# Two-layer transformer: FFNs around a delta-rule, differential and stick-breaking attention mixer

A Trainium2 kernel in Tile, and a series of changes to it. Each change is traced through the code, then its result is given.

For each of two layers the kernel runs an FFN, a mixer and a second FFN on a transposed activation of 1024 × 512, each followed by a residual layer norm. `Stream` loads weight blocks by DMA into `wraw`, ScalarE and VectorE split them into `whi` and `wlo`, and `mm3` accumulates three float32r products into PSUM on TensorE. The mixer computes a chunked gated delta rule for four heads (`prep`, `inverse`, `scan`) and two causal attentions (`diff`, `stick` in `attend`), then projects the results with `w_out`. SBUF pools `const`, `wr`, `ws`, `xp`, `lnp` and `sm` stay open throughout, `ffn` or `mix` with `att` opens beside them, and all eight PSUM banks are shared out among `ps` and the pools of the current stage. Tile derives the waits for data and for slots from tile accesses, and a tile's slot is released only after all of its accessors.

## The inputs

The reference program's inputs, by name, type and shape:

~~~text
x: float32 [1, 512, 1024]
ffn1_w_gu: float32 [2, 1024, 5632]
ffn1_w_down: float32 [2, 2816, 1024]
ffn2_w_gu: float32 [2, 1024, 5632]
ffn2_w_down: float32 [2, 2816, 1024]
ln_g: float32 [2, 3, 1024]
ln_b: float32 [2, 3, 1024]
w_in: float32 [2, 1024, 3592]
conv_w: float32 [2, 4, 1536]
dn_a_log: float32 [2, 4]
dn_dt_bias: float32 [2, 4]
dn_norm_g: float32 [2, 128]
diff_lambda: float32 [2, 4, 32]
diff_norm_g: float32 [2, 64]
sb_norm_g: float32 [2, 64]
w_out: float32 [2, 1024, 1024]
~~~

## The kernel

This version passes the check below.

~~~python
import math
from contextlib import ExitStack
import numpy as np
import concourse.bass as bass
import concourse.tile as tile
from concourse import mybir
F32 = mybir.dt.float32
F32R = mybir.dt.float32r
I32 = mybir.dt.int32
AF = mybir.ActivationFunctionType
ALU = mybir.AluOpType
P = 128
T = 512
D = 1024
KD = D // P
FF = 2816
NJ = FF // P
DEPTH = 2
ALPHA = (2.0 * DEPTH) ** 0.25
LN_EPS = 1e-5
RMS_EPS = 1e-6
CH = 8
PC = 8
HALVES = ((0, 256), (256, 512))
class Ctx:
    pass
class Stream:
    def __init__(self, g, w):
        self.g = g
        self.w = w
        self.at = 0
        self.raw = {}
        self.parts = {}
    def take(self, n):
        a = self.at
        self.at += n
        return a
    def get(self, b, n=1):
        g = self.g
        nc = g.nc
        q = b // PC
        if q not in self.parts:
            c = b // CH
            if c not in self.raw:
                r = g.wr.tile([P, CH * P], F32, name="wraw")
                nc.sync.dma_start(out=r, in_=self.w[c])
                self.raw = {c: r}
            o = (q * PC - c * CH) * P
            r = self.raw[c][:, o:o + PC * P]
            hi = g.ws.tile([P, PC * P], F32R, name="whi")
            lo = g.ws.tile([P, PC * P], F32R, name="wlo")
            nc.scalar.copy(out=hi, in_=r)
            nc.vector.tensor_tensor(out=lo, in0=r, in1=hi.bitcast(F32), op=ALU.subtract)
            self.parts[q] = (hi, lo)
            for old in [k for k in self.parts if k < q - 6]:
                del self.parts[old]
        hi, lo = self.parts[q]
        o = (b - q * PC) * P
        return hi[:, o:o + n * P], lo[:, o:o + n * P]
def mm3(g, out, w, x, first, last):
    nc = g.nc
    whi, wlo = w
    xhi, xlo = x
    nc.tensor.matmul(out=out, lhsT=whi, rhs=xhi, start=first, stop=False)
    nc.tensor.matmul(out=out, lhsT=whi, rhs=xlo, start=False, stop=False)
    nc.tensor.matmul(out=out, lhsT=wlo, rhs=xhi, start=False, stop=last)
def rsqrt(g, pool, out, x, n, tag):
    nc = g.nc
    t = pool.tile([P, n], F32, name=f"{tag}_t")
    nc.vector.tensor_scalar(out=out.bitcast(I32), in0=x.bitcast(I32), scalar1=-0.5, scalar2=float(0x5F3759DF),
                            op0=ALU.mult, op1=ALU.add)
    for _ in range(3):
        nc.vector.tensor_tensor(out=t, in0=out, in1=out, op=ALU.mult)
        nc.vector.scalar_tensor_tensor(out=t, in0=t, scalar=-0.5, in1=x, op0=ALU.mult, op1=ALU.mult)
        nc.vector.scalar_tensor_tensor(out=out, in0=t, scalar=1.5, in1=out, op0=ALU.add, op1=ALU.mult)
class Norm:
    def __init__(self, g, idx, mul, eps):
        self.g = g
        self.idx = idx
        self.mul = mul
        self.eps = eps
        self.t = [None] * KD
    def residual(self, d):
        g = self.g
        xhi, xlo = g.x[d]
        t = g.xp.tile([P, T], F32, name="x")
        g.nc.gpsimd.tensor_tensor(out=t, in0=xhi.bitcast(F32), in1=xlo.bitcast(F32), op=ALU.add)
        self.t[d] = t
    def start(self):
        g = self.g
        self.acc1 = g.lnp.tile([P, T], F32, name="lt")
        self.acc2 = g.lnp.tile([P, T], F32, name="lt")
        self.piv = g.lnp.tile([P, T], F32, name="lt")
    def add(self, d, ps, lo, hi):
        g = self.g
        nc = g.nc
        t = self.t[d]
        r = slice(lo, hi)
        if d == 0:
            nc.vector.scalar_tensor_tensor(out=t, in0=t, scalar=self.mul, in1=ps, op0=ALU.mult, op1=ALU.add)
            pp = g.ps.tile([P, T], F32, name="pa")
            nc.tensor.matmul(out=pp, lhsT=g.ones, rhs=t, start=True, stop=True)
            nc.scalar.mul(out=self.piv, in_=pp, mul=1.0 / P)
            nc.vector.tensor_tensor(out=t, in0=t, in1=self.piv, op=ALU.subtract)
            nc.vector.tensor_copy(out=self.acc1, in_=t)
            nc.scalar.activation(out=self.acc2, in_=t, func=AF.Square)
            return
        if lo == 0:
            nc.vector.scalar_tensor_tensor(out=t, in0=t, scalar=self.mul, in1=self.piv, op0=ALU.mult, op1=ALU.subtract)
        nc.vector.tensor_tensor(out=t[:, r], in0=ps, in1=t[:, r], op=ALU.add)
        sq = g.lnp.tile([P, T], F32, name="lt")
        nc.scalar.activation(out=sq[:, r], in_=t[:, r], func=AF.Square)
        nc.vector.tensor_tensor(out=self.acc1[:, r], in0=self.acc1[:, r], in1=t[:, r], op=ALU.add)
        nc.vector.tensor_tensor(out=self.acc2[:, r], in0=self.acc2[:, r], in1=sq[:, r], op=ALU.add)
    def stats(self, lo, hi):
        g = self.g
        nc = g.nc
        n = (hi - lo) // P
        st = g.ps.tile([P, T], F32, name="pa")
        for i in range(n):
            c = slice(lo + i * P, lo + (i + 1) * P)
            nc.tensor.matmul(out=st[:, 2 * i:2 * i + 2], lhsT=self.acc1[:, c], rhs=g.mean, start=True, stop=True)
            nc.tensor.matmul(out=st[:, 2 * n + 2 * i:2 * n + 2 * i + 2], lhsT=self.acc2[:, c], rhs=g.mean, start=True, stop=True)
        sv = st[:, 0:4 * n].rearrange("p (s i two) -> p s i two", s=2, two=2)
        m = g.sm.tile([P, 2, n], F32, name="ln_m")
        nc.vector.tensor_copy(out=m, in_=sv[:, :, :, 0])
        v = g.sm.tile([P, n], F32, name="ln_v")
        yn = g.sm.tile([P, 2, n], F32, name="ln_yn")
        nc.vector.tensor_tensor(out=v, in0=m[:, 0], in1=m[:, 0], op=ALU.mult)
        nc.vector.scalar_tensor_tensor(out=v, in0=m[:, 1], scalar=self.eps, in1=v, op0=ALU.add, op1=ALU.subtract)
        nc.vector.tensor_scalar(out=v, in0=v, scalar1=self.eps, scalar2=None, op0=ALU.max)
        rsqrt(g, g.sm, yn[:, 0], v, n, "ln_r")
        nc.vector.scalar_tensor_tensor(out=yn[:, 1], in0=m[:, 0], scalar=-1.0, in1=yn[:, 0], op0=ALU.mult, op1=ALU.mult)
        dg = g.lnp.tile([P, 2 * n, P], F32, name="lt")
        ynv = yn.rearrange("p a b -> p (a b)")
        nc.vector.tensor_tensor(out=dg, in0=g.ident.unsqueeze(1).to_broadcast([P, 2 * n, P]),
                                in1=ynv.unsqueeze(2).to_broadcast([P, 2 * n, P]), op=ALU.mult)
        bc = g.ps.tile([P, T], F32, name="pa")
        nc.tensor.matmul(out=bc[:, :2 * n * P], lhsT=g.ones, rhs=dg.rearrange("p a b -> p (a b)"), start=True, stop=True)
        return bc
    def apply(self, bc, lo, hi, final=False):
        g = self.g
        nc = g.nc
        n = hi - lo
        r = slice(lo, hi)
        if lo == 0:
            self.new = [None] * KD
        for d in range(KD):
            t = self.t[d]
            nc.vector.tensor_tensor(out=t[:, r], in0=bc[:, :n], in1=t[:, r], op=ALU.mult)
            nc.vector.tensor_tensor(out=t[:, r], in0=bc[:, n:2 * n], in1=t[:, r], op=ALU.add)
            gi = self.idx * KD + d
            nc.scalar.activation(out=t[:, r], in_=t[:, r], func=AF.Identity, scale=g.lng[:, gi:gi + 1], bias=g.lnb[:, gi:gi + 1])
            if final:
                nc.sync.dma_start(out=g.out[d * P:(d + 1) * P, r], in_=t[:, r])
                continue
            if lo == 0:
                self.new[d] = (g.xp.tile([P, T], F32R, name="x"), g.xp.tile([P, T], F32R, name="x"))
            xhi, xlo = self.new[d]
            nc.scalar.copy(out=xhi[:, r], in_=t[:, r])
            nc.vector.tensor_tensor(out=xlo[:, r], in0=t[:, r], in1=xhi[:, r].bitcast(F32), op=ALU.subtract)
def ffn(g, idx, first, final):
    nc = g.nc
    st = g.st
    with g.tc.tile_pool(name="ffn", bufs=NJ) as fp, \
            g.tc.tile_pool(name="pd", bufs=6, space=bass.MemoryType.PSUM) as g.pd:
        hs = [None] * NJ
        def post(j, pg, pu):
            sg = g.lnp.tile([P, T], F32, name="lt")
            hhi = fp.tile([P, T], F32R, name="hhi")
            hlo = fp.tile([P, T], F32R, name="hlo")
            nc.scalar.activation(out=sg, in_=pg, func=AF.Silu)
            nc.vector.tensor_tensor(out=sg, in0=pu, in1=sg, op=ALU.mult)
            nc.scalar.copy(out=hhi, in_=sg)
            nc.vector.tensor_tensor(out=hlo, in0=sg, in1=hhi.bitcast(F32), op=ALU.subtract)
            hs[j] = (hhi, hlo)
        b0 = st.take(2 * KD * NJ)
        NF = 2
        pgu = [(g.pd.tile([P, T], F32, name="pd"), g.pd.tile([P, T], F32, name="pd")) for _ in range(NF)]
        for lo, hi in HALVES:
            g.ready(lo, hi)
            for k in range(KD):
                for j in range(NF):
                    for part in range(2):
                        mm3(g, pgu[j][part][:, lo:hi], st.get(b0 + (2 * j + part) * KD + k),
                            [v[:, lo:hi] for v in g.x[k]], k == 0, k == KD - 1)
        for j in range(NF):
            post(j, *pgu[j])
        for j in range(NF, NJ):
            pg = g.pd.tile([P, T], F32, name="pd")
            pu = g.pd.tile([P, T], F32, name="pd")
            for part, pt in enumerate((pg, pu)):
                for k in range(KD):
                    mm3(g, pt, st.get(b0 + (2 * j + part) * KD + k), g.x[k], k == 0, k == KD - 1)
            post(j, pg, pu)
        b0 = st.take(KD * NJ)
        def ksum(pt, d, lo, hi):
            for j in range(NJ):
                mm3(g, pt, st.get(b0 + d * NJ + j), [v[:, lo:hi] for v in hs[j]], j == 0, j == NJ - 1)
        nm = Norm(g, idx, 2.0 * ALPHA, 4.0 * LN_EPS)
        for d in range(KD):
            nm.residual(d)
        project_norm(g, nm, ksum, final)
def project_norm(g, nm, ksum, final=False):
    nm.start()
    for d in range(KD - 1):
        pt = g.pd.tile([P, T], F32, name="pd")
        ksum(pt, d, 0, T)
        nm.add(d, pt, 0, T)
    d = KD - 1
    bcs = []
    for lo, hi in HALVES:
        pt = g.pd.tile([P, T], F32, name="pd")
        ksum(pt[:, :hi - lo], d, lo, hi)
        nm.add(d, pt[:, :hi - lo], lo, hi)
        bcs.append(nm.stats(lo, hi))
    if final:
        for bc, (lo, hi) in zip(bcs, HALVES):
            nm.apply(bc, lo, hi, True)
        return
    def ready(lo, hi):
        nm.apply(bcs[0 if lo == 0 else 1], lo, hi)
        g.x = nm.new
    g.ready = ready
NEG = -1.0e30
HEADS = 4
NC = T // P
LEVELS = (1, 2, 4, 8, 16, 32)
def const_masks():
    r = np.arange(P)
    row, col = r[:, None], r[None, :]
    ms = [
        np.where(col >= row, 0.0, NEG),
        np.where(col <= row, 0.0, NEG),
        np.where(col < row, 0.0, NEG),
        (row <= col).astype(np.float64),
    ]
    for m in LEVELS:
        ms.append(((row // (2 * m) == col // (2 * m)) & (row // m % 2 == 0) & (col // m % 2 == 1)).astype(np.float64))
    return np.stack(ms, axis=1).astype(np.float32)
NMASK = 4 + len(LEVELS)
def mid(ap, n):
    return ap.unsqueeze(1).to_broadcast([ap.shape[0], n, ap.shape[1]])
def last(ap, n):
    return ap.unsqueeze(2).to_broadcast([ap.shape[0], ap.shape[1], n])
def proj(g, b0, tile_, pd):
    for k in range(KD):
        mm3(g, pd, g.st.get(b0 + tile_ * KD + k), g.x[k], k == 0, k == KD - 1)
def mixer(g, l):
    nc = g.nc
    st = g.st
    sm = g.sm
    ctx = ExitStack()
    mp = ctx.enter_context(g.tc.tile_pool(name="mix", bufs=4))
    ap_ = ctx.enter_context(g.tc.tile_pool(name="att", bufs=4))
    g.pd = ctx.enter_context(g.tc.tile_pool(name="pd", bufs=2, space=bass.MemoryType.PSUM))
    px_ = ctx.enter_context(g.tc.tile_pool(name="px", bufs=2, space=bass.MemoryType.PSUM))
    py_ = ctx.enter_context(g.tc.tile_pool(name="py", bufs=2, space=bass.MemoryType.PSUM))
    def pd():
        return g.pd.tile([P, T], F32, name="pd")
    def px():
        return px_.tile([P, NC, P], F32, name="px")
    def py():
        return py_.tile([P, T], F32, name="py")
    def pa():
        return g.ps.tile([P, T], F32, name="pa")
    def tmp():
        return g.lnp.tile([P, NC, P], F32, name="lt")
    for half in HALVES:
        g.ready(*half)
    b0 = st.take(17 * KD)
    bank = pa()
    ss = bank[:, 0:64].rearrange("p (w h c two) -> p w h c two", w=2, h=HEADS, c=NC)
    kT, qT, vT, zT = [], [], [], []
    for h in range(HEADS):
        for w, dst in enumerate((kT, qT, vT)):
            i = 3 * h + w
            p = pd()
            proj(g, b0, i, p)
            y = mp.tile([P, T], F32, name="kqv", bufs=12)
            wc = g.conv[:, l, i]
            nc.scalar.mul(out=y, in_=p, mul=wc[:, 3:4])
            for s in (1, 2, 3):
                nc.vector.scalar_tensor_tensor(out=y[:, s:], in0=p[:, :T - s], scalar=wc[:, 3 - s:4 - s], in1=y[:, s:],
                                               op0=ALU.mult, op1=ALU.add)
            nc.scalar.activation(out=y, in_=y, func=AF.Silu)
            dst.append(y)
            if w < 2:
                sq = tmp().rearrange("p c t -> p (c t)")
                nc.scalar.activation(out=sq, in_=y, func=AF.Square)
                for c in range(NC):
                    nc.tensor.matmul(out=ss[:, w, h, c, :], lhsT=sq[:, c * P:(c + 1) * P], rhs=g.ones[:, 0:2],
                                     start=True, stop=True)
    for h in range(HEADS):
        p = pd()
        proj(g, b0, 12 + h, p)
        z = g.xp.tile([P, T], F32, name="x")
        nc.scalar.activation(out=z, in_=p, func=AF.Silu)
        zT.append(z)
    p = pd()
    proj(g, b0, 16, p)
    ba = tmp().rearrange("p c t -> p (c t)")
    nc.scalar.copy(out=ba[0:8], in_=p[0:8])
    gb = pa()
    for c in range(NC):
        nc.tensor.transpose(out=gb[:, c * 8:(c + 1) * 8], in_=ba[0:8, c * P:(c + 1) * P], identity=g.ident[0:8, 0:8])
    gv = gb[:, 0:32].rearrange("p (c x) -> p x c", x=8)
    def small(name, shape=(HEADS, NC)):
        return sm.tile([P] + list(shape), F32, name=name)
    xs = small("xs", (2, HEADS, NC))
    ys = small("ys", (2, HEADS, NC))
    nc.vector.tensor_scalar(out=xs, in0=ss[:, :, :, :, 0], scalar1=RMS_EPS, scalar2=None, op0=ALU.add)
    fl = "p w h c -> p (w h c)"
    rsqrt(g, sm, ys.rearrange(fl), xs.rearrange(fl), 2 * HEADS * NC, "nk")
    rk = ys[:, 0]
    beta = small("beta")
    v = small("gv")
    nc.vector.tensor_scalar(out=beta, in0=gv[:, 0:4], scalar1=-1.0, scalar2=80.0, op0=ALU.mult, op1=ALU.min)
    nc.vector.tensor_tensor(out=v, in0=gv[:, 4:8], in1=last(g.dtb[:, l], NC), op=ALU.add)
    nc.scalar.activation(out=beta, in_=beta, func=AF.Exp)
    nc.vector.tensor_scalar(out=beta, in0=beta, scalar1=1.0, scalar2=None, op0=ALU.add)
    nc.vector.reciprocal(out=beta, in_=beta)
    av = small("gav")
    nc.scalar.activation(out=av, in_=v, func=AF.Abs)
    nc.scalar.activation(out=av, in_=av, func=AF.Exp, scale=-1.0)
    nc.scalar.activation(out=av, in_=av, func=AF.Ln, bias=1.0)
    nc.vector.scalar_tensor_tensor(out=v, in0=v, scalar=0.0, in1=av, op0=ALU.max, op1=ALU.add)
    ea = small("gea", (HEADS,))
    nc.scalar.activation(out=ea, in_=g.alog[:, l], func=AF.Exp)
    nc.vector.scalar_tensor_tensor(out=v, in0=v, scalar=-1.0, in1=last(ea, NC), op0=ALU.mult, op1=ALU.mult)
    cum = pa()
    nG = HEADS * NC
    nc.tensor.matmul(out=cum[:, 0:nG], lhsT=g.mask[:, 3], rhs=v.rearrange("p h c -> p (h c)"), start=True, stop=True)
    nc.tensor.matmul(out=cum[:, nG:2 * nG], lhsT=g.ones, rhs=v.rearrange("p h c -> p (h c)"), start=True, stop=True)
    G = small("G", (2, HEADS, NC))
    nc.vector.tensor_copy(out=G.rearrange(fl), in_=cum[:, 0:2 * nG])
    Gc, Gl = G[:, 0], G[:, 1]
    nG_ = small("negG")
    nc.vector.tensor_scalar(out=nG_, in0=Gc, scalar1=-1.0, scalar2=None, op0=ALU.mult)
    kds = small("kds")
    nc.vector.tensor_tensor(out=kds, in0=Gl, in1=Gc, op=ALU.subtract)
    nc.scalar.activation(out=kds, in_=kds, func=AF.Exp)
    nc.vector.tensor_tensor(out=kds, in0=kds, in1=rk, op=ALU.mult)
    eG = small("eG", (2, HEADS, NC))
    nc.scalar.activation(out=eG, in_=G, func=AF.Exp)
    irk = small("irk")
    nc.vector.tensor_tensor(out=irk, in0=xs[:, 0], in1=rk, op=ALU.mult)
    brk = small("brk")
    nc.vector.tensor_tensor(out=brk, in0=beta, in1=rk, op=ALU.mult)
    s1 = small("s1")
    nc.vector.tensor_tensor(out=s1, in0=brk, in1=rk, op=ALU.mult)
    sq_ = small("sqs")
    nc.vector.tensor_scalar(out=sq_, in0=ys[:, 1], scalar1=float(P) ** -0.5, scalar2=None, op0=ALU.mult)
    sq2 = small("sq2")
    nc.vector.tensor_tensor(out=sq2, in0=sq_, in1=sq_, op=ALU.mult)
    vb, kd, intra, qg, nw, XT = ([None] * HEADS for _ in range(6))
    def ch(c):
        return slice(c * P, (c + 1) * P)
    def prep(h):
        dg = tmp()
        nc.gpsimd.tensor_tensor(out=dg, in0=mid(g.ident, NC), in1=last(Gc[:, h], P), op=ALU.mult)
        pg = px()
        nc.tensor.matmul(out=pg.rearrange("p c t -> p (c t)"), lhsT=g.ones, rhs=dg.rearrange("p c t -> p (c t)"),
                         start=True, stop=True)
        dt = tmp()
        nc.vector.tensor_tensor(out=dt, in0=pg, in1=mid(g.mask[:, 0], NC), op=ALU.add)
        eg = tmp()
        nc.scalar.activation(out=eg, in_=pg, func=AF.Exp)
        for c in range(NC):
            nc.scalar.activation(out=dt[:, c], in_=dt[:, c], func=AF.Exp, bias=nG_[:, h, c:c + 1])
        qg[h] = mp.tile([P, T], F32, name="qg")
        nc.vector.tensor_tensor(out=qg[h], in0=qT[h], in1=eg.rearrange("p c t -> p (c t)"), op=ALU.mult)
        pk, pq = px(), px()
        for c in range(NC):
            nc.tensor.matmul(out=pk[:, c], lhsT=kT[h][:, ch(c)], rhs=kT[h][:, ch(c)], start=True, stop=True)
        for c in range(NC):
            nc.tensor.matmul(out=pq[:, c], lhsT=kT[h][:, ch(c)], rhs=qT[h][:, ch(c)], start=True, stop=True)
        LT = mp.tile([P, NC, P], F32, name="inv", bufs=8)
        for c in range(NC):
            nc.vector.scalar_tensor_tensor(out=LT[:, c], in0=pk[:, c], scalar=s1[:, h, c:c + 1], in1=dt[:, c],
                                           op0=ALU.mult, op1=ALU.mult)
        intra[h] = mp.tile([P, NC, P], F32, name="intra")
        for c in range(NC):
            nc.vector.scalar_tensor_tensor(out=intra[h][:, c], in0=pq[:, c], scalar=rk[:, h, c:c + 1], in1=dt[:, c],
                                           op0=ALU.mult, op1=ALU.mult)
        pn = px()
        for c in range(NC):
            nc.tensor.transpose(out=pn[:, c], in_=kT[h][:, ch(c)], identity=g.ident)
        kb = mp.tile([P, NC, P], F32, name="inv", bufs=8)
        nc.vector.tensor_tensor(out=kb, in0=pn, in1=last(eG[:, 0, h], P), op=ALU.mult)
        kd[h] = mp.tile([P, NC, P], F32, name="kd")
        nc.vector.tensor_tensor(out=kd[h], in0=pn, in1=last(kds[:, h], P), op=ALU.mult)
        pn = px()
        for c in range(NC):
            nc.tensor.transpose(out=pn[:, c], in_=vT[h][:, ch(c)], identity=g.ident)
        vb[h] = mp.tile([P, NC, P], F32, name="vb")
        nc.vector.tensor_tensor(out=vb[h], in0=pn, in1=last(irk[:, h], P), op=ALU.mult)
        return LT, kb
    def inverse(hp, LTs, kbs):
        X, LX = {}, {}
        def flip(h):
            pt = px()
            for c in range(NC):
                nc.tensor.transpose(out=pt[:, c], in_=XT[h][:, c], identity=g.ident)
            nc.scalar.copy(out=X[h], in_=pt)
        for h in hp:
            XT[h] = mp.tile([P, NC, P], F32, name="XT")
            X[h] = mp.tile([P, NC, P], F32, name="inv", bufs=8)
            t = tmp()
            nc.gpsimd.tensor_tensor(out=t, in0=LTs[h], in1=mid(g.mask[:, 4], NC), op=ALU.mult)
            nc.vector.tensor_tensor(out=XT[h], in0=mid(g.ident, NC), in1=t, op=ALU.subtract)
            flip(h)
        for li, m in enumerate(LEVELS[1:]):
            for h in hp:
                LX[h] = tmp()
                nc.gpsimd.tensor_tensor(out=LX[h], in0=LTs[h], in1=mid(g.mask[:, 5 + li], NC), op=ALU.mult)
                pt = px()
                for c in range(NC):
                    nc.tensor.matmul(out=pt[:, c], lhsT=LX[h][:, c], rhs=X[h][:, c], start=True, stop=True)
                Y = mp.tile([P, NC, P], F32, name="inv", bufs=8)
                nc.scalar.copy(out=Y, in_=pt)
                pt = px()
                for c in range(NC):
                    nc.tensor.matmul(out=pt[:, c], lhsT=Y[:, c], rhs=XT[h][:, c], start=True, stop=True)
                nc.vector.tensor_tensor(out=XT[h], in0=XT[h], in1=pt, op=ALU.subtract)
                flip(h)
        for h in hp:
            H = P // 2
            lo, hi = slice(0, H), slice(H, P)
            pt = px()
            for c in range(NC):
                nc.tensor.matmul(out=pt[hi, c, lo], lhsT=LTs[h][lo, c, hi], rhs=X[h][lo, c, lo], start=True, stop=True)
            Y = mp.tile([P, NC, P], F32, name="inv", bufs=8)
            nc.scalar.copy(out=Y[hi, :, lo], in_=pt[hi, :, lo])
            pt = px()
            for c in range(NC):
                nc.tensor.matmul(out=pt[lo, c, hi], lhsT=Y[hi, c, lo], rhs=XT[h][hi, c, hi], start=True, stop=True)
            nc.vector.tensor_tensor(out=XT[h][lo, :, hi], in0=XT[h][lo, :, hi], in1=pt[lo, :, hi], op=ALU.subtract)
            pt = px()
            for c in range(NC):
                nc.tensor.matmul(out=pt[:, c], lhsT=kbs[h][:, c], rhs=XT[h][:, c], start=True, stop=True)
            nw[h] = mp.tile([P, NC, P], F32, name="nw")
            nc.scalar.mul(out=nw[h], in_=pt, mul=-1.0)
    def prep_pair(hp):
        LTs, kbs = {}, {}
        for h in hp:
            LTs[h], kbs[h] = prep(h)
        inverse(hp, LTs, kbs)
    prep_pair((0, 1))
    prep_pair((2, 3))
    b0 = st.take(8 * KD)
    qb, kb_, qa, ka = [], [], [], []
    for i, (dst, sc) in enumerate(((qb, 0.125), (kb_, None), (qa, 32.0 ** -0.5), (ka, None))):
        for j in range(2):
            p = pd()
            proj(g, b0, 2 * i + j, p)
            y = mp.tile([P, T], F32, name="kqv", bufs=12)
            if sc is None:
                nc.vector.tensor_copy(out=y, in_=p)
            else:
                nc.scalar.mul(out=y, in_=p, mul=sc)
            dst.append(y)
    bv = st.take(4 * KD)
    V = []
    pv = [pd(), pd(), py(), py()]
    for k in range(KD):
        xhi, xlo = g.x[k]
        hi, lo = st.get(bv + 4 * k, 4)
        for c in range(NC):
            nc.tensor.matmul(out=pv[c], lhsT=xhi[:, ch(c)], rhs=hi, start=k == 0, stop=False)
            nc.tensor.matmul(out=pv[c], lhsT=xhi[:, ch(c)], rhs=lo, start=False, stop=False)
            nc.tensor.matmul(out=pv[c], lhsT=xlo[:, ch(c)], rhs=hi, start=False, stop=k == KD - 1)
    for c in range(NC):
        y = mp.tile([P, T], F32, name="kqv", bufs=12)
        nc.vector.tensor_copy(out=y, in_=pv[c])
        V.append(y)
    nm = Norm(g, 3 * l + 1, ALPHA, LN_EPS)
    for d in range(KD):
        nm.residual(d)
    oc = [(g.xp.tile([P, T], F32R, name="x"), g.xp.tile([P, T], F32R, name="x")) for _ in range(HEADS)]
    def scan(hp, c, S):
        n = len(hp)
        pv = pa().rearrange("p (h t) -> p h t", t=P)
        for i, h in enumerate(hp):
            nc.tensor.matmul(out=pv[:, i], lhsT=XT[h][:, c], rhs=vb[h][:, c], start=True, stop=c == 0)
            if c:
                nc.tensor.matmul(out=pv[:, i], lhsT=nw[h][:, c], rhs=S[:, i], start=False, stop=True)
        vn = mp.tile([P, n, P], F32, name="vn", bufs=2)
        nc.vector.tensor_tensor(out=vn, in0=pv[:, 0:n], in1=last(brk[:, hp[0]:hp[0] + n, c], P), op=ALU.mult)
        po = pa().rearrange("p (h t) -> p h t", t=P)
        for i, h in enumerate(hp):
            if c:
                nc.tensor.matmul(out=po[:, i], lhsT=qg[h][:, ch(c)], rhs=S[:, i], start=True, stop=False)
            nc.tensor.matmul(out=po[:, i], lhsT=intra[h][:, c], rhs=vn[:, i], start=c == 0, stop=True)
        Sn = None
        if c < NC - 1:
            ps = pa().rearrange("p (h t) -> p h t", t=P)
            for i, h in enumerate(hp):
                nc.tensor.matmul(out=ps[:, i], lhsT=kd[h][:, c], rhs=vn[:, i], start=True, stop=True)
            Sn = mp.tile([P, n, P], F32, name="S", bufs=4)
            if c == 0:
                nc.vector.tensor_copy(out=Sn, in_=ps[:, 0:n])
            else:
                for i, h in enumerate(hp):
                    nc.vector.scalar_tensor_tensor(out=Sn[:, i], in0=S[:, i], scalar=eG[:, 1, h, c:c + 1], in1=ps[:, i],
                                                   op0=ALU.mult, op1=ALU.add)
        o = mp.tile([P, n, P], F32, name="o", bufs=1)
        nc.scalar.copy(out=o, in_=po[:, 0:n])
        sq = mp.tile([P, n, P], F32, name="osq", bufs=1)
        nc.scalar.activation(out=sq, in_=o, func=AF.Square)
        ms = sm.tile([P, n], F32, name="oms")
        f = sm.tile([P, n], F32, name="of")
        hs = slice(hp[0], hp[0] + n)
        nc.vector.tensor_reduce(out=ms, in_=sq, axis=mybir.AxisListType.X, op=ALU.add)
        nc.vector.scalar_tensor_tensor(out=ms, in0=ms, scalar=1.0 / P, in1=sq2[:, hs, c], op0=ALU.mult, op1=ALU.mult)
        nc.vector.tensor_scalar(out=ms, in0=ms, scalar1=RMS_EPS, scalar2=None, op0=ALU.add)
        rsqrt(g, sm, f, ms, n, "orr")
        nc.vector.tensor_tensor(out=f, in0=f, in1=sq_[:, hs, c], op=ALU.mult)
        nc.vector.tensor_tensor(out=o, in0=o, in1=last(f, P), op=ALU.mult)
        pt = pa().rearrange("p (h t) -> p h t", t=P)
        for i in range(n):
            nc.tensor.transpose(out=pt[:, i], in_=o[:, i], identity=g.ident)
        for i, h in enumerate(hp):
            nc.vector.scalar_tensor_tensor(out=o[:, i], in0=pt[:, i], scalar=g.dng[:, l:l + 1], in1=zT[h][:, ch(c)],
                                           op0=ALU.mult, op1=ALU.mult)
            nc.scalar.copy(out=oc[h][0][:, ch(c)], in_=o[:, i])
            nc.vector.tensor_tensor(out=oc[h][1][:, ch(c)], in0=o[:, i], in1=oc[h][0][:, ch(c)].bitcast(F32), op=ALU.subtract)
        return Sn
    S = {}
    for c in range(NC):
        for hp in ((0, 1), (2, 3)):
            S[hp] = scan(hp, c, S.get(hp))
    lv = g.lam[:, l]
    oab = [(mp.tile([P, T], F32R, name="inv", bufs=8), mp.tile([P, T], F32R, name="inv", bufs=8)) for _ in range(4)]
    def attend(qt):
        n = (qt + 1) * P
        dgn = slice(qt * P, n)
        po = pd()
        def values(w, col, h):
            pt = py()
            for k in range(qt + 1):
                nc.tensor.transpose(out=pt[:, ch(k)], in_=w[:, ch(k)], identity=g.ident)
            wT = ap_.tile([P, T], F32, name="at")
            nc.scalar.copy(out=wT[:, 0:n], in_=pt[:, 0:n])
            for k in range(qt + 1):
                nc.tensor.matmul(out=po[:, col:col + 64], lhsT=wT[:, ch(k)], rhs=V[k][:, col:col + 64],
                                 start=k == 0, stop=k == qt)
        def diff(h):
            mx = sm.tile([P, 2], F32, name="mx")
            su = sm.tile([P, 2], F32, name="su")
            pr = []
            for i in range(2):
                r = 64 * (h % 2) + 32 * i
                sc = py()
                nc.tensor.matmul(out=sc[:, 0:n], lhsT=qa[h // 2][r:r + 32, dgn], rhs=ka[h // 2][r:r + 32, 0:n],
                                 start=True, stop=True)
                nc.vector.tensor_tensor(out=sc[:, dgn], in0=sc[:, dgn], in1=g.mask[:, 1], op=ALU.add)
                nc.vector.tensor_reduce(out=mx[:, i:i + 1], in_=sc[:, 0:n], axis=mybir.AxisListType.X, op=ALU.max, negate=True)
                p = ap_.tile([P, T], F32, name="at")
                nc.scalar.activation(out=p[:, 0:n], in_=sc[:, 0:n], func=AF.Exp, bias=mx[:, i:i + 1], accum_out=su[:, i:i + 1])
                pr.append(p)
            nc.vector.reciprocal(out=su, in_=su)
            nc.vector.tensor_tensor(out=su, in0=su, in1=lv, op=ALU.mult)
            p1, p2 = pr
            nc.vector.tensor_scalar(out=p1[:, 0:n], in0=p1[:, 0:n], scalar1=su[:, 0:1], scalar2=None, op0=ALU.mult)
            nc.vector.scalar_tensor_tensor(out=p1[:, 0:n], in0=p2[:, 0:n], scalar=su[:, 1:2], in1=p1[:, 0:n],
                                           op0=ALU.mult, op1=ALU.add)
            values(p1, 64 * h, h)
        def stick(h):
            r = 64 * (h % 2)
            sc = py()
            nc.tensor.matmul(out=sc[:, 0:n], lhsT=qb[h // 2][r:r + 64, dgn], rhs=kb_[h // 2][r:r + 64, 0:n],
                             start=True, stop=True)
            nc.vector.tensor_tensor(out=sc[:, dgn], in0=sc[:, dgn], in1=g.mask[:, 2], op=ALU.add)
            e = ap_.tile([P, T], F32, name="at")
            nc.vector.tensor_scalar(out=e[:, 0:n], in0=sc[:, 0:n], scalar1=30.0, scalar2=None, op0=ALU.min)
            nc.scalar.activation(out=e[:, 0:n], in_=e[:, 0:n], func=AF.Exp)
            nc.scalar.activation(out=e[:, 0:n], in_=e[:, 0:n], func=AF.Ln, bias=1.0)
            nc.vector.tensor_tensor(out=e[:, 0:n], in0=sc[:, 0:n], in1=e[:, 0:n], op=ALU.max)
            cs = ap_.tile([P, T], F32, name="at")
            nc.vector.tensor_tensor_scan(out=cs[:, n - 1::-1] if n == T else cs[:, 0:n][:, ::-1], data0=e[:, 0:n][:, ::-1],
                                         data1=e[:, 0:n][:, ::-1], initial=0.0, op0=ALU.add, op1=ALU.bypass)
            nc.vector.tensor_tensor(out=cs[:, 0:n], in0=sc[:, 0:n], in1=cs[:, 0:n], op=ALU.subtract)
            nc.scalar.activation(out=cs[:, 0:n], in_=cs[:, 0:n], func=AF.Exp)
            values(cs, 256 + 64 * h, h)
        for h in range(HEADS):
            diff(h)
            stick(h)
        o = ap_.tile([P, T], F32, name="at")
        nc.scalar.copy(out=o, in_=po)
        sq = ap_.tile([P, T], F32, name="at")
        nc.scalar.activation(out=sq, in_=o, func=AF.Square)
        ms = sm.tile([P, 8], F32, name="ams")
        f = sm.tile([P, 8], F32, name="af")
        nc.vector.tensor_reduce(out=ms, in_=sq.rearrange("p (h t) -> p h t", t=64), axis=mybir.AxisListType.X, op=ALU.add)
        nc.vector.tensor_scalar(out=ms, in0=ms, scalar1=1.0 / 64, scalar2=RMS_EPS, op0=ALU.mult, op1=ALU.add)
        rsqrt(g, sm, f, ms, 8, "arr")
        ov = o.rearrange("p (h t) -> p h t", t=64)
        nc.vector.tensor_tensor(out=ov, in0=ov, in1=last(f, 64), op=ALU.mult)
        pt = py()
        for k in range(4):
            nc.tensor.transpose(out=pt[:, ch(k)], in_=o[:, ch(k)], identity=g.ident)
        ot = ap_.tile([P, T], F32, name="at")
        nc.scalar.mul(out=ot[:, 0:256], in_=pt[:, 0:256], mul=g.dfg[:, l:l + 1])
        nc.scalar.mul(out=ot[:, 256:512], in_=pt[:, 256:512], mul=g.sbg[:, l:l + 1])
        for k in range(4):
            nc.scalar.copy(out=oab[k][0][:, dgn], in_=ot[:, ch(k)])
            nc.vector.tensor_tensor(out=oab[k][1][:, dgn], in0=ot[:, ch(k)], in1=oab[k][0][:, dgn].bitcast(F32), op=ALU.subtract)
    for qt in range(NC):
        attend(qt)
    bo = st.take(KD * KD)
    os_ = oab + oc
    order = [4, 5, 6, 7, 0, 1, 2, 3]
    def ksum(pt, d, lo, hi):
        for i, k in enumerate(order):
            mm3(g, pt, st.get(bo + d * KD + k), [v_[:, lo:hi] for v_ in os_[k]], i == 0, i == KD - 1)
    project_norm(g, nm, ksum)
    ctx.close()
def program(ctx, tc, a, out, mixer=None):
    g = Ctx()
    g.tc = tc
    g.nc = nc = tc.nc
    g.out = out
    g.a = a
    cp = ctx.enter_context(tc.tile_pool(name="const", bufs=1))
    g.cp = cp
    g.wr = ctx.enter_context(tc.tile_pool(name="wr", bufs=3))
    g.ws = ctx.enter_context(tc.tile_pool(name="ws", bufs=3))
    g.xp = ctx.enter_context(tc.tile_pool(name="xp", bufs=23))
    g.lnp = ctx.enter_context(tc.tile_pool(name="lnp", bufs=5))
    g.sm = ctx.enter_context(tc.tile_pool(name="sm", bufs=2))
    g.ps = ctx.enter_context(tc.tile_pool(name="ps", bufs=2, space=bass.MemoryType.PSUM))
    g.st = Stream(g, a["w"])
    g.ones = cp.tile([P, P], F32, name="ones")
    nc.gpsimd.memset(g.ones, 1.0)
    g.mean = cp.tile([P, 2], F32, name="mean")
    nc.gpsimd.memset(g.mean, 1.0 / D)
    g.ident = cp.tile([P, P], F32, name="ident")
    nc.gpsimd.affine_select(out=g.ident, in_=g.ones, pattern=[[-1, P]], compare_op=ALU.is_equal, fill=0.0,
                            base=0, channel_multiplier=1)
    if mixer:
        g.mask = cp.tile([P, NMASK, P], F32, name="mask")
        nc.scalar.dma_start(out=g.mask, in_=a["mask"])
        for nm in ("conv", "dtb", "alog", "dng", "dfg", "sbg"):
            t = cp.tile(list(a[nm].shape), F32, name=nm)
            nc.scalar.dma_start(out=t, in_=a[nm])
            setattr(g, nm, t)
        for l in range(DEPTH):
            nc.vector.tensor_scalar(out=g.dfg[:, l:l + 1], in0=g.dfg[:, l:l + 1], scalar1=1.0 - (0.8 - 0.6 * math.exp(-0.3 * l)),
                                    scalar2=None, op0=ALU.mult)
        g.lam = cp.tile([P, DEPTH, 2], F32, name="lam")
        with tc.tile_pool(name="lamp", bufs=1) as lp:
            lb = lp.tile([P, DEPTH, 4, 32], F32, name="lamb")
            nc.scalar.dma_start(out=lb, in_=a["lamb"])
            for l in range(DEPTH):
                dv = lb[:, l].rearrange("p (a b) d -> p a b d", b=2)
                lt = lp.tile([P, 2, 32], F32, name="lamt")
                nc.vector.tensor_tensor(out=lt, in0=dv[:, :, 0], in1=dv[:, :, 1], op=ALU.mult)
                le = lp.tile([P, 2], F32, name="lame")
                nc.vector.tensor_reduce(out=le, in_=lt, axis=mybir.AxisListType.X, op=ALU.add)
                nc.scalar.activation(out=le, in_=le, func=AF.Exp)
                lv = g.lam[:, l]
                nc.vector.memset(lv[:, 0:1], 1.0)
                nc.vector.tensor_tensor(out=lv[:, 1:2], in0=le[:, 1:2], in1=le[:, 0:1], op=ALU.subtract)
                nc.vector.tensor_scalar(out=lv[:, 1:2], in0=lv[:, 1:2], scalar1=-(0.8 - 0.6 * math.exp(-0.3 * l)), scalar2=None,
                                        op0=ALU.add)
    nln = DEPTH * 3 * KD
    g.lng = cp.tile([P, nln], F32, name="lng")
    g.lnb = cp.tile([P, nln], F32, name="lnb")
    nc.scalar.dma_start(out=g.lng, in_=a["lng"])
    nc.scalar.dma_start(out=g.lnb, in_=a["lnb"])
    g.x = []
    with tc.tile_pool(name="x0", bufs=KD) as x0:
        for k in range(KD):
            t = x0.tile([P, T], F32, name="x0")
            nc.gpsimd.dma_start(out=t, in_=a["xT"][k * P:(k + 1) * P])
            hi = g.xp.tile([P, T], F32R, name="x")
            lo = g.xp.tile([P, T], F32R, name="x")
            nc.scalar.copy(out=hi, in_=t)
            nc.vector.tensor_tensor(out=lo, in0=t, in1=hi.bitcast(F32), op=ALU.subtract)
            g.x.append((hi, lo))
    g.ready = lambda lo, hi: None
    for l in range(DEPTH):
        ffn(g, 3 * l, l == 0, False)
        if mixer:
            mixer(g, l)
        ffn(g, 3 * l + 2, False, l == DEPTH - 1)
def blocks(w):
    k, n = w.shape
    return w.reshape(k // P, P, n // P, P).transpose(2, 0, 1, 3)
def pack_gu(w):
    b = blocks(w)
    return np.stack([b[:NJ], b[NJ:]], axis=1).reshape(-1, P, P)
def pack(parts):
    w = np.concatenate([p.reshape(-1, P, P) for p in parts], axis=0)
    n = -w.shape[0] % CH
    if n:
        w = np.concatenate([w, np.zeros((n, P, P), w.dtype)], axis=0)
    return np.ascontiguousarray(w.reshape(-1, CH, P, P).transpose(0, 2, 1, 3)).reshape(-1, P, CH * P)
def split_in(w):
    qa, ka, va, qb, kb, vb, c, z, b, a = np.split(w, np.cumsum([256, 256, 256, 256, 256, 256, 1536, 512, 4])[:9].tolist(), axis=1)
    c = blocks(c)
    parts = []
    for h in range(HEADS):
        parts += [c[4 + h], c[h], c[8 + h]]
    ba = np.zeros((D, P), w.dtype)
    ba[:, 0:4] = b
    ba[:, 4:8] = a
    v = np.concatenate([va, vb], axis=1).reshape(KD, P, 4, P).transpose(0, 2, 1, 3)
    return parts + [blocks(z), blocks(ba), blocks(qb), blocks(kb), blocks(qa), blocks(ka), v]
def kernel(**inputs):
    import concourse.bacc as _bacc
    from concourse.bass_utils import run_bass_kernel_spmd as _run
    i = {k: np.asarray(v) for k, v in inputs.items()}
    def every(v):
        return np.ascontiguousarray(np.broadcast_to(v, (P,) + v.shape))
    def cols(v):
        return np.ascontiguousarray(v.reshape(-1, P).T)
    parts = []
    for l in range(DEPTH):
        parts += [pack_gu(i["ffn1_w_gu"][l]), blocks(i["ffn1_w_down"][l])]
        parts += split_in(i["w_in"][l])
        parts += [blocks(i["w_out"][l]), pack_gu(i["ffn2_w_gu"][l]), blocks(i["ffn2_w_down"][l])]
    cw = i["conv_w"].reshape(DEPTH, 4, 3, HEADS, P)[:, :, [1, 0, 2]]
    arrays = {
        "w": pack(parts),
        "xT": np.ascontiguousarray(i["x"][0].T),
        "lng": cols(i["ln_g"]),
        "lnb": cols(i["ln_b"]),
        "conv": np.ascontiguousarray(cw.transpose(4, 0, 3, 2, 1).reshape(P, DEPTH, 12, 4)),
        "dtb": every(i["dn_dt_bias"]),
        "alog": every(i["dn_a_log"]),
        "lamb": every(i["diff_lambda"]),
        "dng": cols(i["dn_norm_g"]),
        "dfg": cols(np.tile(i["diff_norm_g"], (1, 2))),
        "sbg": cols(np.tile(i["sb_norm_g"], (1, 2))),
        "mask": const_masks(),
    }
    nc = _bacc.Bacc("TRN2", target_bir_lowering=False, num_devices=1)
    a = {k: nc.dram_tensor(f"in_{k}", v.shape, F32, kind="ExternalInput").ap() for k, v in arrays.items()}
    out = nc.dram_tensor("out", (D, T), F32, kind="ExternalOutput").ap()
    with tile.TileContext(nc) as tc, ExitStack() as ctx:
        program(ctx, tc, a, out, mixer)
    r = _run(nc, [{f"in_{k}": v for k, v in arrays.items()}], core_ids=[0])
    return np.ascontiguousarray(r.results[0]["out"].T)[None]
~~~

## The check

Each version is built for the chip and then run in the instruction-level simulator with its race detector on. The run must end, and the outputs must be finite and agree with the reference within bounds. A version can fail by a data race (a PSUM bank conflict among them), a semaphore race, a deadlock, NaN or inf, wrong values, a read of memory that it has not written, or a refusal by the build. The simulator fills memory that was never written with NaN and refuses most reads of bytes that still belong to an earlier tile. Tile gives a tile its slot at its first write; tiles of one tag take their slots in the order in which the code first writes them, while other ready work may be reordered; a deadlock over slots is found when the kernel is built.

## Change 1, to the kernel above

~~~diff
--- before.py
+++ after.py
@@ -19,7 +19,7 @@
 ALPHA = (2.0 * DEPTH) ** 0.25
 LN_EPS = 1e-5
 RMS_EPS = 1e-6
-CH = 8
+CH = 16
 PC = 8
 HALVES = ((0, 256), (256, 512))
 class Ctx:
~~~

The change doubles `CH` from 8 to 16, so that each `wraw` tile and each weight DMA carries sixteen blocks, while `PC` stays at 8. Two things are to be checked: whether three `wraw` slots of the new size fit in SBUF beside `ws`, `xp` and the `ffn` or `mix` pool, and whether the offset `o` in `Stream.get` selects part `q` within its chunk.

`wr` has three slots, and a `wraw` tile of `[P, CH * P]` in F32 is now 16 · 128 · 4 B = 8 KiB per partition, so `wr` takes 24 KiB. `ws` takes 2 tags × 3 × 4 = 24 KiB, `xp` 46, `lnp` 10, `const` about 7.0 and `sm` about 3.3, together about 114.3 KiB. The Trainium skill, "SBUF — State Buffer", gives about 208 KiB usable, so about 93.7 remain.

`ffn` needs 2 × 22 × 2 = 88 KiB and fits. In `mix`, `kqv` takes 24 KiB, `inv` 16, the six tags `qg`, `intra`, `kd`, `vb`, `XT` and `nw` 8 each, `vn` 2, `S` 4, `o` and `osq` 1 each: 96 KiB. That exceeds the space left by more than 2 KiB, even before `att`.

The offset `(q * PC - c * CH) * P` is 0 for even `q` and 1024 for odd `q`, and 1024 columns from there stay inside 2048. Selection is right, but the `mix` pool cannot be placed.

Verdict: the build refuses it.

Result: the version was refused by the build.

~~~text
ValueError: Not enough space for pool "mix" with 96 kb per partition, max_allocated=0 in MemoryType.SB. There was 93.5625 kb per partition left
  Pool allocated at kernel.py:254
  line 742, in kernel: with tile.TileContext(nc) as tc, ExitStack() as ctx:
~~~

## Change 2, to the kernel above

~~~diff
--- before.py
+++ after.py
@@ -250,9 +250,10 @@
     nc = g.nc
     st = g.st
     sm = g.sm
+    lam_init = 0.8 - 0.6 * math.exp(-0.3 * l)
     ctx = ExitStack()
     mp = ctx.enter_context(g.tc.tile_pool(name="mix", bufs=4))
-    ap_ = ctx.enter_context(g.tc.tile_pool(name="att", bufs=4))
+    ap_ = ctx.enter_context(g.tc.tile_pool(name="att", bufs=6))
     g.pd = ctx.enter_context(g.tc.tile_pool(name="pd", bufs=2, space=bass.MemoryType.PSUM))
     px_ = ctx.enter_context(g.tc.tile_pool(name="px", bufs=2, space=bass.MemoryType.PSUM))
     py_ = ctx.enter_context(g.tc.tile_pool(name="py", bufs=2, space=bass.MemoryType.PSUM))
~~~

The change raises the `att` pool from four buffers to six and computes a Python value `lam_init` at the head of `mixer`. Two things are to be checked: whether the six `at` slots fit in SBUF beside `mix`, `xp`, `ws` and the other open pools, and whether every `at` tile is read for the last time before its slot is written again.

The outer pools take `wr` 3 × 4 = 12 KiB, `ws` 24, `xp` 46, `lnp` 10, `const` about 7.0 and `sm` about 3.3, together about 102.3 KiB. `mix` adds 96 KiB: `kqv` 24, `inv` 16, six four-slot tags at 8 each, `vn` 2, `S` 4, `o` and `osq` 1 each. The Trainium skill, "SBUF — State Buffer", gives about 208 KiB usable, so about 9.7 KiB remain when `att` opens. Every `at` tile is `[P, T]` in F32, 2 KiB, and `bufs=6` asks for 12 KiB. The request exceeds the room by more than 2 KiB.

On reuse, `diff` writes two `p` tiles and its `values` one `wT`; `stick` writes `e`, `cs` and a `wT`; the end of `attend` writes `o`, `sq` and `ot`. Each group writes three tiles, and Tile releases a slot only after its last reader, so reuse is safe. `lam_init` is a Python number that no printed line reads. Only the size of `att` decides, and the pool cannot be allocated.

Verdict: the build refuses it.

Result: the version was refused by the build.

~~~text
ValueError: Not enough space for pool "att" with 12 kb per partition, max_allocated=0 in MemoryType.SB. There was 9.5625 kb per partition left
  Pool allocated at kernel.py:256
  line 743, in kernel: with tile.TileContext(nc) as tc, ExitStack() as ctx:
~~~

## Change 3, to the kernel above

This one passes the check and is taken as given; a later change starts from it.

~~~diff
--- before.py
+++ after.py
@@ -606,8 +606,11 @@
         for k in range(4):
             nc.scalar.copy(out=oab[k][0][:, dgn], in_=ot[:, ch(k)])
             nc.vector.tensor_tensor(out=oab[k][1][:, dgn], in0=ot[:, ch(k)], in1=oab[k][0][:, dgn].bitcast(F32), op=ALU.subtract)
+    later = []
     for qt in range(NC):
         attend(qt)
+    for f in later:
+        f()
     bo = st.take(KD * KD)
     os_ = oab + oc
     order = [4, 5, 6, 7, 0, 1, 2, 3]
@@ -638,6 +641,10 @@
     g.ident = cp.tile([P, P], F32, name="ident")
     nc.gpsimd.affine_select(out=g.ident, in_=g.ones, pattern=[[-1, P]], compare_op=ALU.is_equal, fill=0.0,
                             base=0, channel_multiplier=1)
+    def after(later, first):
+        tc.add_manual_dep(later.ins, first.ins.name, mybir.DependencyInfo(mybir.DependencyClass.NoSync, mybir.DependencyReason.DATA),
+                          reason="order")
+    g.after = after
     if mixer:
         g.mask = cp.tile([P, NMASK, P], F32, name="mask")
         nc.scalar.dma_start(out=g.mask, in_=a["mask"])
~~~

## Change 4, on top of change 3

~~~diff
--- before.py
+++ after.py
@@ -252,7 +252,7 @@
     sm = g.sm
     ctx = ExitStack()
     mp = ctx.enter_context(g.tc.tile_pool(name="mix", bufs=4))
-    ap_ = ctx.enter_context(g.tc.tile_pool(name="att", bufs=4))
+    ap_ = ctx.enter_context(g.tc.tile_pool(name="att", bufs=5))
     g.pd = ctx.enter_context(g.tc.tile_pool(name="pd", bufs=2, space=bass.MemoryType.PSUM))
     px_ = ctx.enter_context(g.tc.tile_pool(name="px", bufs=2, space=bass.MemoryType.PSUM))
     py_ = ctx.enter_context(g.tc.tile_pool(name="py", bufs=2, space=bass.MemoryType.PSUM))
@@ -295,8 +295,12 @@
         p = pd()
         proj(g, b0, 12 + h, p)
         z = g.xp.tile([P, T], F32, name="x")
-        nc.scalar.activation(out=z, in_=p, func=AF.Silu)
+        silu = nc.scalar.activation(out=z, in_=p, func=AF.Silu)
         zT.append(z)
+    table = nc.scalar.preload_act_table_set("natural_log_exp_and_others")
+    g.after(table, silu)
+    def act(**kw):
+        g.after(nc.scalar.activation(**kw), table)
     p = pd()
     proj(g, b0, 16, p)
     ba = tmp().rearrange("p c t -> p (c t)")
@@ -306,7 +310,7 @@
         nc.tensor.transpose(out=gb[:, c * 8:(c + 1) * 8], in_=ba[0:8, c * P:(c + 1) * P], identity=g.ident[0:8, 0:8])
     gv = gb[:, 0:32].rearrange("p (c x) -> p x c", x=8)
     def small(name, shape=(HEADS, NC)):
-        return sm.tile([P] + list(shape), F32, name=name)
+        return sm.tile([P] + list(shape), F32, name=name, bufs=1)
     xs = small("xs", (2, HEADS, NC))
     ys = small("ys", (2, HEADS, NC))
     nc.vector.tensor_scalar(out=xs, in0=ss[:, :, :, :, 0], scalar1=RMS_EPS, scalar2=None, op0=ALU.add)
@@ -317,7 +321,7 @@
     v = small("gv")
     nc.vector.tensor_scalar(out=beta, in0=gv[:, 0:4], scalar1=-1.0, scalar2=80.0, op0=ALU.mult, op1=ALU.min)
     nc.vector.tensor_tensor(out=v, in0=gv[:, 4:8], in1=last(g.dtb[:, l], NC), op=ALU.add)
-    nc.scalar.activation(out=beta, in_=beta, func=AF.Exp)
+    act(out=beta, in_=beta, func=AF.Exp)
     nc.vector.tensor_scalar(out=beta, in0=beta, scalar1=1.0, scalar2=None, op0=ALU.add)
     nc.vector.reciprocal(out=beta, in_=beta)
     av = small("gav")
@@ -365,9 +369,9 @@
         dt = tmp()
         nc.vector.tensor_tensor(out=dt, in0=pg, in1=mid(g.mask[:, 0], NC), op=ALU.add)
         eg = tmp()
-        nc.scalar.activation(out=eg, in_=pg, func=AF.Exp)
+        act(out=eg, in_=pg, func=AF.Exp)
         for c in range(NC):
-            nc.scalar.activation(out=dt[:, c], in_=dt[:, c], func=AF.Exp, bias=nG_[:, h, c:c + 1])
+            act(out=dt[:, c], in_=dt[:, c], func=AF.Exp, bias=nG_[:, h, c:c + 1])
         qg[h] = mp.tile([P, T], F32, name="qg")
         nc.vector.tensor_tensor(out=qg[h], in0=qT[h], in1=eg.rearrange("p c t -> p (c t)"), op=ALU.mult)
         pk, pq = px(), px()
@@ -536,8 +540,8 @@
         n = (qt + 1) * P
         dgn = slice(qt * P, n)
         po = pd()
-        def values(w, col, h):
-            pt = py()
+        def values(w, col):
+            pt = pd()
             for k in range(qt + 1):
                 nc.tensor.transpose(out=pt[:, ch(k)], in_=w[:, ch(k)], identity=g.ident)
             wT = ap_.tile([P, T], F32, name="at")
@@ -557,7 +561,7 @@
                 nc.vector.tensor_tensor(out=sc[:, dgn], in0=sc[:, dgn], in1=g.mask[:, 1], op=ALU.add)
                 nc.vector.tensor_reduce(out=mx[:, i:i + 1], in_=sc[:, 0:n], axis=mybir.AxisListType.X, op=ALU.max, negate=True)
                 p = ap_.tile([P, T], F32, name="at")
-                nc.scalar.activation(out=p[:, 0:n], in_=sc[:, 0:n], func=AF.Exp, bias=mx[:, i:i + 1], accum_out=su[:, i:i + 1])
+                act(out=p[:, 0:n], in_=sc[:, 0:n], func=AF.Exp, bias=mx[:, i:i + 1], accum_out=su[:, i:i + 1])
                 pr.append(p)
             nc.vector.reciprocal(out=su, in_=su)
             nc.vector.tensor_tensor(out=su, in0=su, in1=lv, op=ALU.mult)
@@ -565,7 +569,7 @@
             nc.vector.tensor_scalar(out=p1[:, 0:n], in0=p1[:, 0:n], scalar1=su[:, 0:1], scalar2=None, op0=ALU.mult)
             nc.vector.scalar_tensor_tensor(out=p1[:, 0:n], in0=p2[:, 0:n], scalar=su[:, 1:2], in1=p1[:, 0:n],
                                            op0=ALU.mult, op1=ALU.add)
-            values(p1, 64 * h, h)
+            return lambda: values(p1, 64 * h)
         def stick(h):
             r = 64 * (h % 2)
             sc = py()
@@ -574,18 +578,23 @@
             nc.vector.tensor_tensor(out=sc[:, dgn], in0=sc[:, dgn], in1=g.mask[:, 2], op=ALU.add)
             e = ap_.tile([P, T], F32, name="at")
             nc.vector.tensor_scalar(out=e[:, 0:n], in0=sc[:, 0:n], scalar1=30.0, scalar2=None, op0=ALU.min)
-            nc.scalar.activation(out=e[:, 0:n], in_=e[:, 0:n], func=AF.Exp)
-            nc.scalar.activation(out=e[:, 0:n], in_=e[:, 0:n], func=AF.Ln, bias=1.0)
+            act(out=e[:, 0:n], in_=e[:, 0:n], func=AF.Exp)
+            act(out=e[:, 0:n], in_=e[:, 0:n], func=AF.Ln, bias=1.0)
             nc.vector.tensor_tensor(out=e[:, 0:n], in0=sc[:, 0:n], in1=e[:, 0:n], op=ALU.max)
             cs = ap_.tile([P, T], F32, name="at")
             nc.vector.tensor_tensor_scan(out=cs[:, n - 1::-1] if n == T else cs[:, 0:n][:, ::-1], data0=e[:, 0:n][:, ::-1],
                                          data1=e[:, 0:n][:, ::-1], initial=0.0, op0=ALU.add, op1=ALU.bypass)
             nc.vector.tensor_tensor(out=cs[:, 0:n], in0=sc[:, 0:n], in1=cs[:, 0:n], op=ALU.subtract)
-            nc.scalar.activation(out=cs[:, 0:n], in_=cs[:, 0:n], func=AF.Exp)
-            values(cs, 256 + 64 * h, h)
+            act(out=cs[:, 0:n], in_=cs[:, 0:n], func=AF.Exp)
+            return lambda: values(cs, 256 + 64 * h)
         for h in range(HEADS):
-            diff(h)
-            stick(h)
+            for unit in (diff, stick):
+                later.append(unit(h))
+                if len(later) > 1:
+                    later.pop(0)()
+        later.append(lambda: finish(qt, po))
+    def finish(qt, po):
+        dgn = slice(qt * P, (qt + 1) * P)
         o = ap_.tile([P, T], F32, name="at")
         nc.scalar.copy(out=o, in_=po)
         sq = ap_.tile([P, T], F32, name="at")
~~~

The change defers `values` and `finish` through `later`, moves the transposes of `values` to `pd`, orders activations behind a table preload, and resizes `att` and `small`. Two things are to be checked: whether five `at` and two `pd` slots suffice for the tiles that units waiting in `later` keep live, and whether the edges around `table` form no cycle with data or slot waits.

`later` is first in, first out; each `attend` adds nine entries and pops at most eight. In `attend(3)`, when `finish` of `qt` 2 is popped, four results wait in four of five `at` slots. Inside that `finish`, `o` takes the slot `e` left and `sq` that of the oldest result, whose remaining readers, the transposes in `values`, need just a `pd` slot and run ahead. `ot` and the two `p` of the next `diff` reuse what `o`, `sq` and `ot` leave, and `wT` follows into the second `p`'s slot after `scalar_tensor_tensor`. Each later unit takes the slots of the last `wT` and of the oldest result in the same way. In `pd`, one slot holds `po`, the other the current `pt`; the next `po` is first written after `finish` has copied its predecessor. Five slots are 10 KiB; `bufs=1` in `small` saves 1184 B, leaving about 10.9 KiB.

`table` follows `silu`, and every `act` follows `table`. `silu` reads `p` of its own projection and writes `z`, with 16 + 4 of 23 `xp` slots held. All it waits for stands above it, so the edges run one way.

Verdict: it passes the check.

Result: the version passed the check.

## Change 5, on top of change 4

~~~diff
--- before.py
+++ after.py
@@ -326,11 +326,11 @@
     nc.vector.reciprocal(out=beta, in_=beta)
     av = small("gav")
     nc.scalar.activation(out=av, in_=v, func=AF.Abs)
-    nc.scalar.activation(out=av, in_=av, func=AF.Exp, scale=-1.0)
-    nc.scalar.activation(out=av, in_=av, func=AF.Ln, bias=1.0)
+    act(out=av, in_=av, func=AF.Exp, scale=-1.0)
+    act(out=av, in_=av, func=AF.Ln, bias=1.0)
     nc.vector.scalar_tensor_tensor(out=v, in0=v, scalar=0.0, in1=av, op0=ALU.max, op1=ALU.add)
     ea = small("gea", (HEADS,))
-    nc.scalar.activation(out=ea, in_=g.alog[:, l], func=AF.Exp)
+    act(out=ea, in_=g.alog[:, l], func=AF.Exp)
     nc.vector.scalar_tensor_tensor(out=v, in0=v, scalar=-1.0, in1=last(ea, NC), op0=ALU.mult, op1=ALU.mult)
     cum = pa()
     nG = HEADS * NC
@@ -343,10 +343,10 @@
     nc.vector.tensor_scalar(out=nG_, in0=Gc, scalar1=-1.0, scalar2=None, op0=ALU.mult)
     kds = small("kds")
     nc.vector.tensor_tensor(out=kds, in0=Gl, in1=Gc, op=ALU.subtract)
-    nc.scalar.activation(out=kds, in_=kds, func=AF.Exp)
+    act(out=kds, in_=kds, func=AF.Exp)
     nc.vector.tensor_tensor(out=kds, in0=kds, in1=rk, op=ALU.mult)
     eG = small("eG", (2, HEADS, NC))
-    nc.scalar.activation(out=eG, in_=G, func=AF.Exp)
+    act(out=eG, in_=G, func=AF.Exp)
     irk = small("irk")
     nc.vector.tensor_tensor(out=irk, in0=xs[:, 0], in1=rk, op=ALU.mult)
     brk = small("brk")
~~~

The change issues the remaining Exp and Ln activations of the gate computation, on `av`, `ea`, `kds` and `eG`, through `act`, which orders each behind `table`. Two things are to be checked: whether `silu`, which `table` follows, needs no result or slot that waits on these activations, and whether the in-place steps on `av` and `kds` keep their order in the single-slot `small` tiles.

`silu` is the activation of `h` = 3. Its `p` is the sixteenth `pd` tile of the call, twelve for `kqv` and four for `z`; with two slots it waits for the fourteenth, which the Silu of `h` = 1 reads. Its `z` brings `xp` to 16 + 4 = 20 of 23 slots, after the second `g.ready` has released the eight `t` tiles. All of these accesses stand above `table`. In the same call `av`, `ea`, `kds` and `eG` feed none of them, so the order runs from `silu` to `table` to the gate activations and never back.

`av` is written by Abs, rewritten by Exp with `scale=-1.0`, rewritten by Ln with `bias=1.0`, and read into `v`. `kds` is written by a subtraction, rewritten by Exp, then multiplied by `rk`. Tile records each in-place access, and the edge adds an order without removing a wait. Each name occurs once per `mixer` call, so a single slot is requested again only in layer 1, after layer 0's last readers, such as the products into `kd[h]`. Those readers need nothing from layer 1.

Verdict: it passes the check.

Result: the version passed the check.

## Change 6, on top of change 4

~~~diff
--- before.py
+++ after.py
@@ -326,11 +326,11 @@
     nc.vector.reciprocal(out=beta, in_=beta)
     av = small("gav")
     nc.scalar.activation(out=av, in_=v, func=AF.Abs)
-    nc.scalar.activation(out=av, in_=av, func=AF.Exp, scale=-1.0)
-    nc.scalar.activation(out=av, in_=av, func=AF.Ln, bias=1.0)
+    act(out=av, in_=av, func=AF.Exp, scale=-1.0)
+    act(out=av, in_=av, func=AF.Ln, bias=1.0)
     nc.vector.scalar_tensor_tensor(out=v, in0=v, scalar=0.0, in1=av, op0=ALU.max, op1=ALU.add)
     ea = small("gea", (HEADS,))
-    nc.scalar.activation(out=ea, in_=g.alog[:, l], func=AF.Exp)
+    act(out=ea, in_=g.alog[:, l], func=AF.Exp)
     nc.vector.scalar_tensor_tensor(out=v, in0=v, scalar=-1.0, in1=last(ea, NC), op0=ALU.mult, op1=ALU.mult)
     cum = pa()
     nG = HEADS * NC
@@ -343,10 +343,10 @@
     nc.vector.tensor_scalar(out=nG_, in0=Gc, scalar1=-1.0, scalar2=None, op0=ALU.mult)
     kds = small("kds")
     nc.vector.tensor_tensor(out=kds, in0=Gl, in1=Gc, op=ALU.subtract)
-    nc.scalar.activation(out=kds, in_=kds, func=AF.Exp)
+    act(out=kds, in_=kds, func=AF.Exp)
     nc.vector.tensor_tensor(out=kds, in0=kds, in1=rk, op=ALU.mult)
     eG = small("eG", (2, HEADS, NC))
-    nc.scalar.activation(out=eG, in_=G, func=AF.Exp)
+    act(out=eG, in_=G, func=AF.Exp)
     irk = small("irk")
     nc.vector.tensor_tensor(out=irk, in0=xs[:, 0], in1=rk, op=ALU.mult)
     brk = small("brk")
@@ -369,9 +369,9 @@
         dt = tmp()
         nc.vector.tensor_tensor(out=dt, in0=pg, in1=mid(g.mask[:, 0], NC), op=ALU.add)
         eg = tmp()
-        act(out=eg, in_=pg, func=AF.Exp)
+        nc.scalar.activation(out=eg, in_=pg, func=AF.Exp)
         for c in range(NC):
-            act(out=dt[:, c], in_=dt[:, c], func=AF.Exp, bias=nG_[:, h, c:c + 1])
+            nc.scalar.activation(out=dt[:, c], in_=dt[:, c], func=AF.Exp, bias=nG_[:, h, c:c + 1])
         qg[h] = mp.tile([P, T], F32, name="qg")
         nc.vector.tensor_tensor(out=qg[h], in0=qT[h], in1=eg.rearrange("p c t -> p (c t)"), op=ALU.mult)
         pk, pq = px(), px()
~~~

The change issues the gate activations on `av`, `ea`, `kds` and `eG` through `act`, and returns the Exp activations of `prep` to plain `nc.scalar.activation` calls. Two things are to be checked: whether `eg` and `dt` in `prep` are still computed only after everything they need is in place, and whether the edges from the gate activations to `table` form no cycle with data or slot waits.

In `prep`, `eg` reads `pg`, which a matmul fills from `g.ones` and `dg`, and `dg` reads `Gc[:, h]`. `dt` is first written as `pg` plus `g.mask[:, 0]` and then rewritten by four Exp calls whose bias `nG_` is the negated `Gc`. Tile takes these waits from the operands, which are the same in a plain `nc.scalar.activation` call. `Gc` is copied from `cum`, a product of `v`, and `v` has read `av` after its Ln and `ea` after its Exp. Both of those are issued by `act`, so data alone places `eg` and `dt` behind `table`.

Five gate activations on four tiles now have an edge to `table`, and `table` has one to `silu`. `silu` needs the 24 matmuls of its projection, one of two `pd` slots freed by the Silu of `h` = 1, and the twentieth of 23 `xp` slots. The gate tiles lie in single-slot `small` tags, which `silu` does not touch. Nothing `silu` waits for reads a gate tile of its own call, so no path leads back and no cycle exists.

Verdict: it passes the check.

Result: the version passed the check.

## Change 7, to the kernel above

~~~diff
--- before.py
+++ after.py
@@ -504,7 +504,7 @@
                 for i, h in enumerate(hp):
                     nc.vector.scalar_tensor_tensor(out=Sn[:, i], in0=S[:, i], scalar=eG[:, 1, h, c:c + 1], in1=ps[:, i],
                                                    op0=ALU.mult, op1=ALU.add)
-        o = mp.tile([P, n, P], F32, name="o", bufs=1)
+        o = mp.tile([P, n, P], F32, name="o", bufs=2)
         nc.scalar.copy(out=o, in_=po[:, 0:n])
         sq = mp.tile([P, n, P], F32, name="osq", bufs=1)
         nc.scalar.activation(out=sq, in_=o, func=AF.Square)
~~~

The change gives the tag `o` in `scan` two buffers instead of one, leaving `osq` and the other tags of `mix` as they are. Two things are to be checked: whether the added `o` slot fits in SBUF beside the rest of `mix`, `att` and the outer pools, and whether each `o` tile keeps its slot until the writes to `oc` have read it.

An `o` tile is `[P, n, P]` in F32 with `n` = 2, which is 1 KiB per partition. `mix` held `kqv` 24 KiB, `inv` 16, six four-slot tags at 8 each, `vn` 2, `S` 4, `o` and `osq` 1 each, 96 in all; the second `o` slot makes 97. The outer pools take 12 for `wr`, 24 for `ws`, 46 for `xp`, 10 for `lnp`, and about 10.3 for `const` and `sm`. Of about 208 KiB usable, about 8.7 remain, and `att` asks for 4 × 2 = 8 KiB, so it fits.

`scan` runs eight times per layer, and from the third call on an `o` takes a slot that an earlier `o` has left. `o` is copied from `po`, read by Square, scaled by `f`, transposed into `pt`, and overwritten per head; then the copy into `oc[h][0]` and the subtraction into `oc[h][1]` read it. Tile counts all of these as accessors, so the slot is released after both heads' subtractions. `osq` keeps one slot, free after `tensor_reduce`. Each reuse therefore follows the last read.

Verdict: it passes the check.

Result: the version passed the check.
